# A change to a kernel

A Trainium2 kernel in raw Bass. Each change is traced through the code before it is run; then its result is given, and at the end why.

## The inputs

From the reference program:

~~~python
D_MODEL = 1024
BATCH = 1
SEQ = 512
DEPTH = 1
HEAD_DIM = 64
ATTN_WIDTH = D_MODEL // 2
N_ATTN_HEADS = ATTN_WIDTH // HEAD_DIM
N_KV_HEADS = 2
KV_WIDTH = N_KV_HEADS * HEAD_DIM
WINDOW = 128
BLOCK = 128
ROPE_THETA = 500000.0
ROTARY_DIM = HEAD_DIM // 4
POOL_WINDOWS = (2, 4, 8, 16)
N_POOL_GROUPS = len(POOL_WINDOWS)
POOL_WIDTH = D_MODEL // 2
POOL_GROUP_WIDTH = POOL_WIDTH // N_POOL_GROUPS
MIX_WIDTH = ATTN_WIDTH + POOL_WIDTH
IN_WIDTH = ATTN_WIDTH + 2 * KV_WIDTH + POOL_WIDTH
D_FF = 2816
EPS = 1e-6
DEPTH_2 = 2
CHUNK = 64
ROPE_THETA_2 = 10000.0
A_Q_HEADS = (D_MODEL // 2) // HEAD_DIM
A_KV_HEADS = A_Q_HEADS // 4
A_WINDOW = 128
A_PREV_CHUNKS = A_WINDOW // CHUNK
B_KEY_DIM = 128
B_VAL_DIM = 128
B_HEADS = (D_MODEL // 2) // B_VAL_DIM
B_BLOCK = 32
C_HEADS = D_MODEL // HEAD_DIM
C_PREV_CHUNKS = 8
REL_CLIP = 128
CONV_WIDTH = 3
A_Q_DIM = A_Q_HEADS * HEAD_DIM
A_KV_DIM = A_KV_HEADS * HEAD_DIM
B_QK_DIM = B_HEADS * B_KEY_DIM
B_V_DIM = B_HEADS * B_VAL_DIM
def setup_inputs(seed=0):
    out = dict(first_inputs(seed))
    for name, value in second_inputs(seed + 1).items():
        if name != "x":
            out[name + "_2"] = value
    return out
def setup_inputs(seed=0):
    import zlib
    import numpy as np
    out = dict(_drawn_inputs(seed))
    spreads = {}
    factors = {'sink_logits': 64.0, 'even_sinks_2': 64.0, 'hgrn_norm_w_2': 7.749, 'ffn_conv_b_2': 3.335}
    for name, (base, spread) in spreads.items():
        noise = np.random.default_rng([zlib.crc32(name.encode()), seed]).standard_normal(out[name].shape)
        drawn = base * np.exp(spread * noise) if base else spread * noise
        out[name] = jnp.asarray(drawn.astype(out[name].dtype))
    for name, factor in factors.items():
        out[name] = (out[name] * factor).astype(out[name].dtype)
    return out
~~~

## The kernel

This version passes the check below. Parts that the changes do not touch are left out, as marked.

~~~python
import concourse.bass as bass
import numpy as np
from concourse import mybir
from contextlib import ExitStack
F32 = mybir.dt.float32
F32R = mybir.dt.float32r
U32 = mybir.dt.uint32
ALU = mybir.AluOpType
ACT = mybir.ActivationFunctionType
P = 128
T = 512
D = 1024
KD = D // P
# ... lines 14 to 24 left out
PAIR = 2 * KD * P
# ... lines 26 to 42 left out
class Stage:
    def __init__(self, name, kind, pairs, groups, evac, first=0, lead=0):
        self.name, self.kind, self.pairs, self.groups, self.evac = name, kind, pairs, groups, evac
        self.first, self.lead = first, lead
        self.woven = evac in ("stream", "split", "weave", "weave_add", "weave_hold")
    def tile_ends(self):
# ... lines 49 to 51 left out
        return [self.lead + KD * (j + 1) for j in range(self.groups)] if self.woven else []
STAGES = [
# ... lines 54 to 58 left out
    Stage("in3", "in", 12, 16, "stream", lead=64), Stage("out3", "in", KD // 2, 2 * KD, "split", first=4),
# ... lines 60 to 64 left out
    _s.q0, _s.g0, _s.p0 = _q, _g, _p
# ... lines 66 to 93 left out
    if step < 2 * KD or step >= 2 * KD * pairs or step % 4:
        return None
    return first.q0 + step // (2 * KD) + 1, step % (2 * KD) // 4
PIECED = [p[0] for a, b in WOVEN for g in range(2 * KD * (BY[a].pairs + BY[b].pairs))
# ... lines 98 to 104 stand in the diff
        eng.wait_ge(sem, count)
def chunk(t, m, width=T):
    if isinstance(m, int):
        return t[:, m * width:(m + 1) * width]
    return t[:, bass.ds(m * width, width)]
def column(t, c):
    return t[:, c:c + 1] if isinstance(c, int) else t[:, bass.ds(c, 1)]
def repeat(eng, n, body, first=0, last=0):
# ... lines 113 to 124 left out
def build(nc, x_t, vecs, weights, mixer_consts, pool_tab, small_consts, pool_w, sinks, rel_bias, out_t, scratch, skew, stop=None):
# ... lines 126 to 128 left out
    with ExitStack() as ctx:
        base = nc.sbuf_base
        place = [(base + 31) // 32 * 32]
        ROOM = T * 4
        def at(name, shape, dt, offset):
            return nc.alloc_sbuf_tensor_at(name, shape, dt, offset=offset)
        def new(name, words, dt=F32):
            t = at(name, [P, words], dt, place[0])
            place[0] += (words * 4 + 31) // 32 * 32
            return t
        def sem(name):
            return ctx.enter_context(nc.semaphore(name))
        act_at = place[0]
        act = new("act", 2 * KF * T, F32R)
        x_at = place[0]
        x_split = new("x_split", 2 * KD * T, F32R)
        h = new("h", KD * T)
        raw = new("raw", 2 * PAIR)
        w_hi = new("w_hi", 2 * PAIR, F32R)
# ... lines 148 to 153 stand in the diff
        sq = new("sq", 2 * T)
        ssum = new("ssum", T)
        rstd = new("rstd", T)
        vec = new("vec", NVEC)
# ... lines 158 to 160 left out
        arena_words = (place[0] - base + 3) // 4
        ctx.enter_context(nc.sbuf_tensor("arena", [P, arena_words], F32))
        ident, mean_d, mean_head = small[:, 0:P], small[:, P:2 * P], small[:, 2 * P:3 * P]
        proj = at("proj", [P, 24 * T], F32, act_at)
        mconst = at("mconst", [P, 3 * T], F32, act_at + 24 * ROOM)
# ... lines 166 to 170 left out
        squares = at("squares", [P, KD * T], F32, act_at)
        open_hi = at("open_hi", [P, PAIR], F32R, act_at + 8 * ROOM)
        open_lo = at("open_lo", [P, PAIR], F32R, act_at + 12 * ROOM)
        y = at("y", [P, KD * T], F32, x_at)
        up_at = lambda n, words, k: at(n, [P, words], F32, act_at + k * ROOM)
        pool_at = act_at + 14 * ROOM
        pw = at("pw", [P, 4 * P], F32, pool_at)
        ptab = at("ptab", [P, 4 * TAIL], F32, pool_at + ROOM)
        csum = at("csum", [P, T + 1 + 2 * PAD], F32, pool_at + 6 * ROOM)
        pool_e = at("pool_e", [P, T + 1], F32, pool_at + 8 * ROOM)
        PLACE = [list(range(10)), [0, 1, 2, 3, 20, 21, 22, 23, 4, 16, 5, 17, 6, 18, 7, 19, 0, 8, 9, 1, 10, 11]]
        g_vtok = [up_at("g_vtok0", T, 10), up_at("g_vtok1", T, 2)]
        g_swap = [up_at("g_swap0", T, 11), up_at("g_swap1", T, 3)]
        g_exps = [up_at("g_exps0", 4 * T, 16), up_at("g_exps1", 4 * T, 12)]
        g_turned = [[up_at("g_turned00", 2 * T, 12), up_at("g_turned01", 2 * T, 20)],
                    [up_at("g_turned10", 2 * T, 4), up_at("g_turned11", 2 * T, 6)]]
        hf, hv, hq, hg = (proj[:, k * T:(k + 4) * T] for k in (0, 4, 16, 20))
# ... lines 188 to 194 stand in the diff
        biases = up_at("biases", 4 * T, 22)
        mask3 = up_at("mask3", P, 26)
        ps = ctx.enter_context(nc.psum_tensor("ps", [P, 8 * T], F32))
        bank = lambda b, n=1: ps[:, b * T:(b + n) * T]
        STATS_BANK, WARM_BANK = 4, 7
        SCORE_BANK, TURN_BANK = 4, 6
# ... lines 201 to 220 left out
        evacuated = sem("evacuated")
# ... lines 222 to 249 left out
        csum_done = sem("csum_done")
        csum_used = sem("csum_used")
        pool_diff = sem("pool_diff")
# ... lines 253 to 258 stand in the diff
        w_max = sem("w_max")
        w_probs = sem("w_probs")
        w_normed = sem("w_normed")
        w_turned = sem("w_turned")
# ... lines 263 to 315 left out
        def pool_gpsimd(eng):
            for g, w in enumerate(POOL_WINDOWS):
# ... lines 318 to 322 left out
                eng.tensor_tensor(pool_e[:, :], csum[:, PAD + half:PAD + half + T + 1], csum[:, PAD - half:PAD - half + T + 1],
                                  ALU.subtract).then_inc(csum_used, 1)
                eng.wait_ge(csum_used, g + 1)
                eng.tensor_tensor(pool_e[:, :], pool_e[:, :], ptab[:, g * TAIL:g * TAIL + T + 1], ALU.mult).then_inc(pool_step, 1)
                eng.wait_ge(pool_step, 2 * g + 1)
                eng.tensor_tensor(gated[:, :], pool_e[:, 0:T], pool_e[:, 1:T + 1], ALU.add).then_inc(pool_step, 1)
                eng.wait_ge(pool_step, 2 * g + 2)
                eng.tensor_tensor(own, gated[:, :], own, ALU.subtract).then_inc(pool_diff, 1)
        def skewed(hd):
            return skew[hd, 0:5 * P * P].rearrange("(p w) -> p w", w=5 * P)[:, P - 1:P - 1 + T]
        def bias_gpsimd(eng):
            for hd in range(16):
# ... lines 335 to 338 left out
                if hd >= 4:
                    eng.wait_ge(w_max, 8 * (hd // 2 - 1))
                eng.dma_start(own, skewed(hd)).then_inc(bias_landed[hd % 2], 16)
                eng.wait_ge(bias_landed[hd % 2], 16 * (hd // 2 + 1))
# ... lines 343 to 348 stand in the diff
                i, k = divmod(g - 1, st.first)
                return i, k, k == st.first - 1
            i, k = divmod(g - 1 - st.first * KD, KD - st.first)
            return KD + i, st.first + k, k == KD - st.first - 1
# ... lines 353 to 358 left out
        PARTS = ((0, 1), (2,), (3,))
        NPARTS = len(PARTS)
        STEPS = KD * NPARTS
        def blocks_of(u):
            c, s = divmod(u, NPARTS)
            own, at_ = [], 0
            for n in PARTS[s]:
                own.append((n, at_, (n + 1) * P))
                at_ += (n + 1) * P
            return c, s, own, at_
        def rows_up_to(u):
            c, s = divmod(u, NPARTS)
            return 2 * (NB * c + PARTS[s][0])
        def pair_bank(c):
            return bank(1 + c % 2 * 2)
        def weigh_at(u, hh):
            return chunk(weigh, u % 2 * 2 + hh)
        def turned_at(u):
            return turned[:, u % 2 * 2 * T:(u % 2 + 1) * 2 * T].rearrange("p (a t) -> p a t", a=2)
        def row_col(u, hh=0, n=1):
# ... lines 379 to 385 stand in the diff
                pe.wait_ge(w_normed, u + 1)
                if u >= 1:
                    pe.wait_ge(w_copied, u)
                for hh in range(2):
# ... lines 390 to 411 stand in the diff
                pe.wait_ge(w_copied, u + 1)
                if s == 0 and c >= 2:
                    pe.wait_ge(w_mix, c - 1)
                for n, at_, w in own:
                    for j in range(n + 1):
                        for hh in range(2):
                            vc = (c // 4 * NB + j) * T + c % 4 * P + 64 * hh
                            ins = pe.matmul(pair_bank(c)[64 * hh:64 * hh + 64, n * P:(n + 1) * P], v_tok[:, vc:vc + 64],
                                            turned_at(u)[:, hh, at_ + j * P:at_ + (j + 1) * P], start=j == 0, stop=j == n)
                ins.then_inc(w_weighed, 1)
        def slot_act(eng, i):
            u = i - 2
            if 0 <= u < STEPS:
                w = blocks_of(u)[3]
                eng.wait_ge(w_turned, u + 1)
# ... lines 427 to 429 left out
                eng.activation(turned_at(u)[:, :, 0:w], both[:, :, 0:w], ACT.Copy).then_inc(w_copied, 1)
            c, s = divmod(i - 6, NPARTS)
            if s == 0 and 0 <= c < KD:
                eng.wait_ge(w_weighed, NPARTS * (c + 1))
                eng.activation(chunk(mix_hi, c), pair_bank(c), ACT.Copy).then_inc(w_mix_hi, 1)
            if 0 <= i < STEPS:
                c, s, own, _ = blocks_of(i)
                for part, (n, at_, w) in enumerate(own):
                    for hh in range(2):
                        eng.wait_ge(w_max, rows_up_to(i) + 2 * part + hh + 1)
# ... lines 440 to 445 stand in the diff
                c, s, own, _ = blocks_of(u)
                rows = 2 * len(own)
                eng.wait_ge(w_probs, rows_up_to(u) + rows)
                link(eng.reciprocal(INV[:, part_col(u, n=rows)], ROW[:, part_col(u, n=rows)]))
                for part, (n, at_, w) in enumerate(own):
                    for hh in range(2):
                        p = weigh_at(u, hh)[:, at_:at_ + w]
                        ins = eng.tensor_scalar(p, p, INV[:, part_col(u, part, hh)], None, ALU.mult)
                ins.then_inc(w_normed, 1)
# ... lines 455 to 467 stand in the diff
            if s == 0 and 0 <= c < KD:
                eng.wait_ge(w_mix_hi, c + 1)
                eng.tensor_tensor(chunk(mix_lo, c), pair_bank(c), chunk(mix_hi, c).bitcast(F32), ALU.subtract).then_inc(w_mix, 1)
        GPARTS = (((0,), (1,), (2,), (3,)), ((0, 1), (2,), (3,)))
        GSTEPS = [4 * len(p) for p in GPARTS]
        def grouped_blocks(a, u):
            c, s = divmod(u, len(GPARTS[a]))
            own, at_, keys = [], 0, 0
            for n in GPARTS[a][s]:
                lo, hi = max(0, n - ATTENTIONS[a]["back"]), min(NB - 1, n + ATTENTIONS[a]["ahead"])
                own.append((n, lo, hi, at_, (hi - lo + 1) * P))
                at_ += (hi - lo + 1) * P + 1
# ... lines 480 to 484 left out
        def grouped_col(u, part=0, hh=0, n=1):
            return slice(4 * (u % 4) + 2 * part + hh, 4 * (u % 4) + 2 * part + hh + n)
# ... lines 487 to 496 left out
        def grouped_pe(pe, a, i):
            u0 = a * GSTEPS[0]
            u = i - 2
            if 0 <= u < GSTEPS[a]:
                c, s, own, _ = grouped_blocks(a, u)
# ... lines 502 to 504 left out
                for hh in range(2):
                    to = 0
                    for n, lo, hi, at_, w in own:
                        for j in range(hi - lo + 1):
                            ins = pe.transpose(bank(TURN_BANK + hh)[:, to:to + P], exps_at(a, u, hh)[:, at_ + j * P:at_ + (j + 1) * P], ident)
                            to += P
                ins.then_inc(g_turned_ps, 1)
            if 0 <= i < GSTEPS[a]:
                c, s, own, _ = grouped_blocks(a, i)
# ... lines 514 to 519 left out
                for n, lo, hi, at_, w in own:
                    for hh in range(2):
                        rows = slice(64 * hh, 64 * hh + 64)
                        keys = tile_at(a, KEYS[a]) if hh == c // 2 else g_swap[a]
                        ins = pe.matmul(bank(SCORE_BANK + hh)[:, to:to + w], tile_at(a, ROPED[a][1 + c])[rows, n * P:(n + 1) * P],
                                        keys[rows, lo * P:(hi + 1) * P], start=True, stop=True)
# ... lines 526 to 528 left out
            if 0 <= u < GSTEPS[a]:
                c, s, own, _ = grouped_blocks(a, u)
# ... lines 531 to 536 left out
                for n, lo, hi, at_, w in own:
# ... lines 538 to 547 left out
        def grouped_act(eng, a, i):
            u0 = a * GSTEPS[0]
            u = i - 2
            if 0 <= u < GSTEPS[a]:
# ... lines 552 to 556 left out
                eng.activation(g_turned_at(a, u)[:, :, 0:w], both[:, :, 0:w], ACT.Copy).then_inc(g_copied, 1)
            c = mixed_at(a, i)
            if c is not None:
                eng.wait_ge(g_weighed, u0 + len(GPARTS[a]) * (c + 1))
                eng.activation(chunk(mix_hi, c), pair_bank(c), ACT.Copy).then_inc(mix_hi_ready, 1)
            if 0 <= i < GSTEPS[a]:
                c, s, own, _ = grouped_blocks(a, i)
                for part, (n, lo, hi, at_, w) in enumerate(own):
                    for hh in range(2):
                        eng.wait_ge(g_max, grouped_rows(a, i) + 2 * part + hh + 1)
                        p = exps_at(a, i, hh)[:, at_:at_ + w + 1]
                        eng.activation(p, p, ACT.Exp, bias=NEG[:, grouped_col(i, part, hh)], scale=-1.0,
                                       accum_out=ROW[:, grouped_col(i, part, hh)]).then_inc(g_exped, 1)
        def grouped_dve(eng, a, i, link):
            u0 = a * GSTEPS[0]
            u = i - 1
            if 0 <= u < GSTEPS[a]:
                c, s, own, _ = grouped_blocks(a, u)
                rows = 2 * len(own)
                eng.wait_ge(g_exped, grouped_rows(a, u) + rows)
                link(eng.reciprocal(INV[:, grouped_col(u, n=rows)], ROW[:, grouped_col(u, n=rows)]))
                for part, (n, lo, hi, at_, w) in enumerate(own):
                    for hh in range(2):
                        p = exps_at(a, u, hh)[:, at_:at_ + w]
                        ins = eng.tensor_scalar(p, p, INV[:, grouped_col(u, part, hh)], None, ALU.mult)
                ins.then_inc(g_normed, 1)
            if 0 <= i < GSTEPS[a]:
                c, s, own, _ = grouped_blocks(a, i)
                eng.wait_ge(g_scores, u0 + i + 1)
                to = 0
                for part, (n, lo, hi, at_, w) in enumerate(own):
                    for hh in range(2):
                        k = 8 * a + 2 * c + hh
                        eng.tensor_copy(exps_at(a, i, hh)[:, at_ + w:at_ + w + 1], neg_sink[:, k:k + 1])
                        eng.tensor_tensor_reduce(out=exps_at(a, i, hh)[:, at_:at_ + w], in0=bank(SCORE_BANK + hh)[:, to:to + w],
                                                 in1=key_bias(n, lo, hi - lo + 1), scale=-0.125, scalar=neg_sink[:, k:k + 1],
                                                 op0=ALU.add, op1=ALU.min, accum_out=NEG[:, grouped_col(i, part, hh)]).then_inc(g_max, 1)
                    to += w
            c = mixed_at(a, i)
            if c is not None:
                eng.wait_ge(mix_hi_ready, KD * a + 4 + c + 1)
                eng.tensor_tensor(chunk(mix_lo, c), pair_bank(c), chunk(mix_hi, c).bitcast(F32), ALU.subtract).then_inc(mix_ready, 1)
# ... lines 599 to 604 left out
        def rope_dve(eng, a, j):
# ... lines 606 to 610 left out
            eng.tensor_tensor(prod[:, :], bank(2 * ((st.g0 + j) % 2)), sin, ALU.mult).then_inc(g_rope_read, 1)
            eng.tensor_tensor(up[:, :], tile_at(a, j), cos, ALU.mult).then_inc(rope_cos, 1)
# ... lines 613 to 625 left out
        def hgrn_pe(pe, g):
# ... lines 627 to 642 left out
            if 0 <= hd < 4 and e == 14:
# ... lines 644 to 646 left out
                for b in range(NHB - 1):
                    n, r = divmod(b, 4)
                    w = slice(hd * T + n * P, hd * T + (n + 1) * P)
                    rows = slice(32 * r, 32 * r + 32)
# ... lines 651 to 683 left out
        def hgrn_act(eng, g):
# ... lines 685 to 705 left out
            if 0 <= hd < 4 and e == 7:
                eng.wait_ge(hg_tp, 2 * hd + 1)
                eng.activation(chunk(hf, hd), bank(O_BANK), ACT.Copy).then_inc(hg_tb, 1)
            if 0 <= hd < 4 and e == 13:
                eng.wait_ge(hg_tp, 2 * hd + 2)
                eng.activation(chunk(hv, hd), bank(O_BANK), ACT.Copy).then_inc(hg_ta, 1)
# ... lines 712 to 722 left out
            if 0 <= hd < 4 and e == 15:
                eng.wait_ge(hg_gated, hd + 1)
                eng.activation(chunk(mix_hi, 4 + hd), chunk(hg, hd), ACT.Copy).then_inc(mix_hi_ready, 1)
        def hgrn_begin_dve(eng, link):
# ... lines 727 to 730 left out
            eng.tensor_tensor(lb_m[:, 4:8], lb1, lb_s[:, 0:4], ALU.subtract).then_inc(lb_ready, 1)
# ... lines 732 to 735 left out
        def hgrn_dve(eng, g, link):
# ... lines 737 to 743 left out
            if g == 38:
# ... lines 745 to 749 left out
                eng.tensor_scalar(hk[:, :], hf, -1.0, 1.0, ALU.mult, ALU.add).then_inc(hg_f, 1)
# ... lines 751 to 757 left out
            if g == 57:
                eng.wait_ge(hg_cum, 1)
                cum = hc[:, :].rearrange("p (b l) -> p b l", l=HGRN_BLOCK)
                eng.tensor_tensor(hf.rearrange("p (b l) -> p b l", l=HGRN_BLOCK),
                                  cum[:, :, HGRN_BLOCK - 1:HGRN_BLOCK].to_broadcast([P, 4 * NHB, HGRN_BLOCK]), cum,
                                  ALU.subtract).then_inc(hg_diff, 1)
            if g == 66:
                eng.wait_ge(hg_exp, 2)
                eng.tensor_copy(decay, he[:, HGRN_BLOCK - 1::HGRN_BLOCK])
                eng.tensor_tensor(hf, hk[:, :], hf, ALU.mult).then_inc(hg_kend, 1)
# ... lines 768 to 770 left out
            for hd in range(4):
                at_ = 64 + 2 * KD * hd
                if g in (at_ + 15, at_ + 17):
# ... lines 774 to 777 left out
                    for b in range(8) if g == at_ + 15 else range(8, NHB - 1):
# ... lines 779 to 783 left out
                        else:
                            eng.wait_ge(hg_state, (NHB - 1) * hd + b)
                            eng.scalar_tensor_tensor(to, state[hd % 2][:, state_col(b)], decay[:, NHB * hd + b:NHB * hd + b + 1], add,
                                                     ALU.mult, ALU.add).then_inc(hg_state, 1)
            hd, e = divmod(g - 80, 2 * KD)
            if 0 <= hd < 4 and e == 0:
                eng.wait_ge(evacuated, BY["in2"].g0 + 2 * hd + 10)
                eng.tensor_tensor(chunk(hq, hd), chunk(hq, hd), chunk(he, hd), ALU.mult).then_inc(hg_q, 1)
# ... lines 792 to 800 left out
            if 0 <= hd < 4 and e == 11:
# ... lines 802 to 805 left out
                eng.tensor_tensor(o_norm[:, :].rearrange("p (n v) -> p n v", v=P), bank(O_BANK).rearrange("p (n v) -> p n v", v=P),
                                  h_inv[:, :, None].to_broadcast([P, NB, P]), ALU.mult).then_inc(hg_on, 1)
            if 0 <= hd < 4 and e == 14:
                eng.wait_ge(hg_turned, hd + 1)
                eng.wait_ge(hg_sig, 2)
                eng.scalar_tensor_tensor(chunk(hg, hd), bank(S_BANK), column(vec, COL["hgrn_norm_w_2"] + hd), chunk(hg, hd),
                                         ALU.mult, ALU.mult).then_inc(hg_gated, 1)
# ... lines 813 to 854 left out
        def _(sp):
# ... lines 856 to 902 left out
        def _(pe):
# ... lines 904 to 1043 left out
            def value_product(st, pair, kk, n):
                q, k, first = st.q0 + pair, 4 * (pair % 2) + kk, 2 * ((st.g0 + 1) % 2)
                b = ((6, 7, 2 - first, 3 - first), (first, first + 1, 5, 6))[pair // 2][n]
                at_ = q % 2 * PAIR + kk * T
                return product(b, chunk(x_split, k)[:, n * P:(n + 1) * P], chunk(x_split, KD + k)[:, n * P:(n + 1) * P],
                               w_hi[:, at_:at_ + T], w_lo[:, at_:at_ + T], k == 0, k == KD - 1)
            def values_pe(st):
# ... lines 1051 to 1069 left out
                for pair in range(1, 4):
                    for kk in range(4):
                        for n in range(NB):
# ... lines 1073 to 1081 left out
                            if pair == 2 and kk == 0 and n == NB - 1:
                                pe.wait_ge(w_v_done, 1)
# ... lines 1084 to 1104 left out
            def stream_pe(pe, st):
                values_pe(st)
                for g in range(st.lead + 1, IN3_STEPS + 1):
# ... lines 1108 to 1111 left out
                    if k == 0 and j < 2:
                        pe.wait_ge(w_v_done, (3, 5)[j])
# ... lines 1114 to 1287 left out
        def round_weights(eng, q, i, per):
# ... lines 1289 to 1293 left out
            eng.activation(w_hi[:, w], raw[:, w], ACT.Copy).then_inc(hi_rounded, 1)
        def round_piece(eng, piece):
            if piece:
# ... lines 1297 to 1301 left out
                eng.activation(w_hi[:, w], raw[:, w], ACT.Copy).then_inc(hi_piece, 1)
# ... lines 1303 to 1310 left out
        def rest_weights(eng, q, i, per):
# ... lines 1312 to 1315 left out
            eng.tensor_tensor(w_lo[:, w], raw[:, w], w_hi[:, w].bitcast(F32), ALU.subtract).then_inc(lo_rounded, 1)
# ... lines 1317 to 1332 left out
        def round_x(eng, n, m, col):
            eng.activation(chunk(x_split, m), chunk(h, m), ACT.Copy, scale=column(vec, col + m)).then_inc(x_hi_ready, 1)
        def rest_x(eng, n, m, col):
            wait(eng, x_hi_ready, KD * n + m + 1)
            eng.scalar_tensor_tensor(chunk(x_split, KD + m), chunk(h, m), column(vec, col + m),
                                     chunk(x_split, m).bitcast(F32), ALU.mult, ALU.subtract).then_inc(x_ready, 1)
        @block.scalar
        def _(eng):
# ... lines 1341 to 1371 left out
            def break_out_act(st, bar):
                q = st.q0 + st.pairs
                for m in range(KD):
                    if m < 3:
                        round_piece(eng, (q - 1, m + 1))
                    elif m < 7:
                        if m == 3:
                            eng.wait_ge(raw_landed[q % 2], 16 * (q // 2 + 1))
                        eng.activation(open_piece(open_hi, m - 3), k_piece(raw, q, m - 3), ACT.Copy)\
# ... lines 1381 to 1388 left out
            def next_weights_piece(st, q, p):
# ... lines 1390 to 1392 left out
                eng.activation(next_piece(w_hi, st, q + 1, p), next_piece(raw, st, q + 1, p), ACT.Copy)\
# ... lines 1394 to 1429 left out
            def break_act(st, bar):
# ... lines 1431 to 1433 left out
                for part in range(2):
                    eng.activation(last_part(w_hi, q - 1, part), last_part(raw, q - 1, part), ACT.Copy)\
                        .then_inc(hi_rounded if part else last_hi, 1)
# ... lines 1437 to 1439 left out
                if not ends:
                    eng.wait_ge(raw_landed[q % 2], 16 * (q // 2 + 1))
                    eng.activation(tile_half(w_hi, q, 1), tile_half(raw, q, 1), ACT.Copy).then_inc(tile1_hi, 1)
# ... lines 1443 to 1449 left out
                eng.activation(tile_half(w_hi, q, 0), tile_half(raw, q, 0), ACT.Copy).then_inc(hi_rounded, 1)
                chunks_act(st, bar, q)
            eng.wait_ge(vec_landed, 16)
            eng.activation(tiny[:, 250:251], vec[:, 0:1], ACT.Copy)
            for j in range(X_LOADS):
                last = j == X_LOADS - 1
                eng.wait_ge(raw_landed[0] if last else first_landed[j], 16)
                eng.activation(first_piece(w_hi, j), first_piece(raw, j), ACT.Copy).then_inc(hi_rounded if last else first_hi, 1)
# ... lines 1458 to 1463 left out
            for st in stages:
                if st.name in IN:
                    a = IN.index(st.name)
                    end = KD * st.groups
                    for g in range(1, end + 1):
                        if g == (7, 26)[a]:
                            root(st.stat)
                        if a == 0 and g in (25, 33, 41, 49):
                            p = (g - 25) // KD
                            eng.wait_ge(pool_ps, p + 1)
                            eng.activation(chunk(mix_hi, 4 + p), bank(4 + p), ACT.Copy, scale=column(vec, COL["pool_scale"] + p))\
# ... lines 1475 to 1482 left out
                        if g == end - 14:
                            eng.wait_ge(g_v_ps, a + 1)
                            eng.activation(g_vtok[a][:, :], pair_bank(0), ACT.Copy).then_inc(g_v_done, 1)
# ... lines 1486 to 1488 left out
                if st.name in OUT:
                    a = OUT.index(st.name)
                    for g in range(1, KD * KD // (2 if a else 1) + 1):
# ... lines 1492 to 1495 left out
                        i, _, end = split_block(st, g)
# ... lines 1497 to 1503 left out
                    continue
                if st.name == "in3":
                    for g in range(1, IN3_STEPS + 1):
# ... lines 1507 to 1512 stand in the diff
                            fh, n = g // 61, (g - 29) % NB
                            if n == NB - 1:
                                eng.wait_ge(pair_done, st.q0 + 2 * fh + 2)
                            else:
                                eng.wait_ge(w_v_ps, 3 * fh + n + 1)
                            eng.wait_ge(inv_ready, st.stat + 1)
                            first = 2 * ((st.g0 + 1) % 2)
                            b = ((6, 7, 2 - first, 3 - first), (first, first + 1, 5, 6))[fh][n]
# ... lines 1521 to 1526 stand in the diff
                        round_piece(eng, pieces_at(IN3, OUT3, IN3_STEPS + g))
                    break_out_act(st, BARRIERS[st.name])
                    continue
# ... lines 1530 to 1544 left out
                def pair_step(i, s, per, st=st, f0=f0):
                    f = s + 2 * i
                    if st.evac in ("silu", "conv"):
                        next_weights(i, s, per)
                        wait(eng, gate_ready, f0 + 1 + f)
                        eng.activation(gated[:, :], gate[:, :], ACT.Silu if st.evac == "silu" else ACT.Gelu)\
                            .then_inc(gated_ready, 1)
                    if st.evac in ("add", "hold"):
# ... lines 1553 to 1556 left out
                        for k, m in enumerate(ms):
# ... lines 1558 to 1565 left out
                    if st.evac in ("silu", "conv"):
                        wait_act(eng, prod_ready, f0 + 1 + f)
                        eng.activation(chunk(act, f), prod[:, :], ACT.Copy).then_inc(prod_hi, 1)
# ... lines 1569 to 1587 left out
        def _(eng):
# ... lines 1589 to 1597 left out
            def evacuate_half(st, hf):
# ... lines 1599 to 1604 left out
                if st.evac == "add":
                    to = half_chunk(h, KD - 1, hf)
                    ins = eng.scalar_tensor_tensor(to, own, st.factor, to, ALU.mult, ALU.add)
# ... lines 1608 to 1636 left out
            def scale_half(st, bar, m, hf):
# ... lines 1638 to 1643 left out
                if bar["kind"] == "final":
                    own = half_chunk(h, m, hf)
                    eng.scalar_tensor_tensor(own, own, column(vec, bar["col"] + m), inv_half(st, hf), ALU.mult, ALU.mult)\
# ... lines 1647 to 1659 left out
                eng.scalar_tensor_tensor(product_at[:, cols(hf)], half_chunk(y, m, hf), column(vec, bar["col"] + m),
                                         inv_half(st, hf), ALU.mult, ALU.mult).then_inc(scaled_ready if hf else a_scaled, 1)
# ... lines 1662 to 1735 left out
            def break_dve(st, bar):
                q, n = st.q0 + st.pairs, DOWNS.index(st.name)
                eng.wait_ge(last_hi, n + 1)
                eng.tensor_tensor(last_part(w_lo, q - 1, 0), last_part(raw, q - 1, 0), last_part(w_hi, q - 1, 0).bitcast(F32),
                                  ALU.subtract).then_inc(last_lo, 1)
                eng.wait_ge(pair_done, q - 2)
                own = bank(2 * ((st.g0 + KD - 2) % 2))
                if st.evac == "add":
                    to = chunk(h, KD - 2)
                    eng.scalar_tensor_tensor(to, own, st.factor, to, ALU.mult, ALU.add).then_inc(evacuated, 1)
# ... lines 1746 to 1748 left out
                eng.tensor_tensor(last_part(w_lo, q - 1, 1), last_part(raw, q - 1, 1), last_part(w_hi, q - 1, 1).bitcast(F32),
                                  ALU.subtract).then_inc(lo_rounded, 1)
# ... lines 1751 to 1766 left out
                for m in range(KD + 2):
                    if m < KD:
                        scale_half(st, bar, m, 0)
                    if m == 1:
                        eng.wait_ge(hi_rounded, whole_rounds(q))
                        eng.tensor_tensor(tile_half(w_lo, q, 0), tile_half(raw, q, 0), tile_half(w_hi, q, 0).bitcast(F32),
                                          ALU.subtract).then_inc(lo_rounded, 1)
# ... lines 1774 to 1785 left out
            for j in range(X_LOADS):
# ... lines 1787 to 1791 left out
                eng.tensor_tensor(first_piece(w_lo, j), first_piece(raw, j), first_piece(w_hi, j).bitcast(F32), ALU.subtract)\
# ... lines 1793 to 1797 left out
            for st in stages:
                if st.name in IN:
# ... lines 1800 to 1803 left out
                    for g in range(1, end + 1):
# ... lines 1805 to 1807 left out
                        if g == (8, 31)[a]:
                            if a == 0:
# ... lines 1810 to 1812 left out
                                link(eng.tensor_scalar(neg_sink, sink_col, -1.0, None, ALU.mult))
                                eng.memset(gate[:, :], 1.0)
# ... lines 1815 to 1817 left out
                            eng.tensor_copy(rstd[:, :], bank(STATS_BANK)).then_inc(rstd_ready, 1)
# ... lines 1819 to 1821 left out
                        if g % KD == 0 and (a == 0 or g >= 4 * KD):
                            for j in (0, 1, 2, 3) if a and g == 4 * KD else (g // KD - 1,):
                                wait_tile(eng, st, j)
                                b = {2: TURN_BANK, 3: TURN_BANK + 1, 4: 3}.get(j if a else 0, 2 * ((st.g0 + j) % 2))
                                eng.tensor_tensor(tile_at(a, j), bank(b), rstd[:, :], ALU.mult).then_inc(evacuated, 1)
# ... lines 1827 to 1830 left out
                        if a == 0 and g in (26, 34, 42, 50):
                            p = (g - 26) // KD
                            eng.wait_ge(mix_hi_ready, p + 1)
                            eng.scalar_tensor_tensor(chunk(mix_lo, 4 + p), bank(4 + p), column(vec, COL["pool_scale"] + p),
                                                     chunk(mix_hi, 4 + p).bitcast(F32), ALU.mult, ALU.subtract).then_inc(mix_ready, 1)
# ... lines 1836 to 1844 left out
                if st.name in OUT:
                    a = OUT.index(st.name)
                    link(eng.memset(ssum[:, :], 0.0))
                    for g in range(1, KD * KD // (2 if a else 1) + 1):
                        grouped_dve(eng, a, slot_at(a, KD * INS[a].groups + g), link)
                        i, _, end = split_block(st, g)
                        m = i % KD
                        if end:
# ... lines 1853 to 1856 left out
                            else:
                                if i >= KD:
                                    eng.wait_ge(evacuated, st.g0 + m + 1)
                                eng.scalar_tensor_tensor(chunk(h, m), own, st.factor, chunk(h, m), ALU.mult, ALU.add).then_inc(evacuated, 1)
# ... lines 1861 to 1875 left out
                if st.name == "in3":
                    for g in range(1, IN3_STEPS + 1):
                        if g in SLOTS:
                            slot_dve(eng, SLOTS[g], link)
# ... lines 1880 to 1882 left out
                        if g == 31:
                            eng.wait_ge(spread, st.stat + 1)
                            eng.tensor_copy(rstd[:, :], bank(STATS_BANK)).then_inc(rstd_ready, 1)
                            eng.wait_ge(rstd_ready, 6)
# ... lines 1887 to 1900 stand in the diff
                            eng.tensor_copy(chunk(y, i), bank(2 * ((st.g0 + i) % 2))).then_inc(evacuated, 1)
                        rest_piece(eng, pieces_at(IN3, OUT3, IN3_STEPS + g - 2))
                    break_out_dve(st, BARRIERS[st.name])
                    continue
                if st.kind == "in" and st.evac in ("silu", "conv", "project"):
                    rest_weights(eng, st.q0 + 2, 0, 0)
                    inverse(st.stat)
                    eng.tensor_copy(rstd[:, :], bank(STATS_BANK)).then_inc(rstd_ready, 1)
# ... lines 1909 to 1925 left out
                def pair_step(i, s, per, st=st, f0=f0, conv0=conv0, layer=layer):
# ... lines 1927 to 1931 left out
                    if st.evac in ("silu", "conv"):
                        wait(eng, pair_done, done)
                        if st.evac == "silu":
                            eng.tensor_tensor(gate[:, :], bank(b), rstd[:, :], ALU.mult).then_inc(gate_ready, 1)
                            eng.tensor_tensor(up[:, :], bank(b + 1), rstd[:, :], ALU.mult).then_inc(evacuated, 1)
                        else:
                            eng.tensor_tensor(shifted[:, 2:], bank(b), rstd[:, :], ALU.mult).then_inc(u_ready, 1)
                            eng.tensor_tensor(up[:, :], bank(b + 1), rstd[:, :], ALU.mult).then_inc(evacuated, 1)
# ... lines 1940 to 1943 left out
                            eng.tensor_scalar(prod[:, :], shifted[:, 2:], tap[2], cb, ALU.mult, ALU.add)\
                                .then_inc(conv_a, 1)
                            wait(eng, conv_a, conv0 + 1 + f)
                            eng.scalar_tensor_tensor(gate[:, :], shifted[:, 1:T + 1], tap[1], prod[:, :], ALU.mult, ALU.add)\
                                .then_inc(conv_b, 1)
                            wait(eng, conv_b, conv0 + 1 + f)
                            eng.scalar_tensor_tensor(gate[:, :], shifted[:, 0:T], tap[0], gate[:, :], ALU.mult, ALU.add)\
# ... lines 1951 to 1954 left out
                        eng.tensor_tensor(prod[:, :], gated[:, :], up[:, :], ALU.mult).then_inc(prod_ready, 1)
                    elif st.evac == "project":
# ... lines 1957 to 1959 left out
                        eng.tensor_tensor(out, both, rstd[:, None, :].to_broadcast([P, 2, T]), ALU.mult)\
                            .then_inc(evacuated, 1)
                    elif st.kind == "in" or s % 2:
                        wait_act(eng, pair_done, done)
                        ms = [2 * s + 4 * i, 2 * s + 1 + 4 * i] if st.kind == "in" else [s // 2 + 2 * i]
                        for k, m in enumerate(ms):
                            if st.evac == "add":
                                ins = eng.scalar_tensor_tensor(chunk(h, m), bank(b + k), st.factor, chunk(h, m), ALU.mult, ALU.add)
# ... lines 1968 to 1970 left out
                        for k, m in enumerate(ms):
# ... lines 1972 to 1976 left out
                    if st.evac in ("silu", "conv"):
                        wait(eng, prod_hi, f0 + 1 + f)
                        eng.tensor_tensor(chunk(act, KF + f), prod[:, :], chunk(act, f).bitcast(F32), ALU.subtract)\
# ... lines 1980 to 1999 left out
        def _(eng):
# ... lines 2001 to 2011 left out
            for st in stages:
# ... lines 2013 to 2025 left out
                if st.name in HALVED and BARRIERS[st.name]["kind"] == "post":
                    bar, n = BARRIERS[st.name], HALVED.index(st.name)
                    tail = bar["x_index"] is None
                    for hf in range(2):
                        for m in (0, 1, 3, 4, 6, 7) if tail else range(KD):
# ... lines 2031 to 2036 left out
                            eng.tensor_tensor(own, own, (gate, gated)[m % (3 if tail else 2)][:, cols(hf)], ALU.add).then_inc(done, 1)
# ... lines 2038 to 2137 left out
~~~

## The check

Each version is built for the chip and then run in the instruction-level simulator with its race detector on. The run must end, and the outputs must be finite and agree with the reference within bounds. A version can fail by a data race, a semaphore race, a deadlock, NaN or inf, wrong values, a read of memory that it has not written, or a refusal by the build. The simulator fills memory that was never written with NaN and refuses most reads of bytes that still belong to an earlier tile.

## Change 1, to the kernel above

~~~diff
--- before.py
+++ after.py
@@ -98,7 +98,7 @@
           for p in [pieces_at(BY[a], BY[b], g)] if p and p[1] == 0]
 def whole_rounds(q):
     return q + 1 - sum(p <= q for p in PIECED)
-SLOTS = {84 + 16 * i // 3 if i < 21 else 196 + 28 * (i - 21) // 6: i for i in range(28)}
+SLOTS = {86 + 16 * i // 3 if i < 21 else 198 + 26 * (i - 21) // 6: i for i in range(28)}
 ATTENTIONS = [dict(back=1, ahead=1), dict(back=1, ahead=0)]
 def wait(eng, sem, count):
     if not isinstance(count, int) or count > 0:
@@ -148,6 +148,7 @@
         w_lo = new("w_lo", 2 * PAIR, F32R)
         gate = new("gate", T)
         gated = new("gated", T)
+        up_ring_at = place[0]
         up = new("up", T)
         prod = new("prod", T)
         shifted = new("shifted", T + 2)
@@ -188,7 +189,9 @@
         hk, he, hc = up_at("hk", 4 * T, 4), up_at("he", 4 * T, 8), up_at("hc", 4 * T, 12)
         state = [up_at("state0", 4 * T, 28), up_at("state1", 4 * T, 36)]
         s_t, reset, o_norm, o_sq = sq, gated, gate, prod
-        ring = up_at("ring", 6 * T, 0)
+        up_ring = at("up_ring", [P, T], F32R, up_ring_at)
+        ring_hi = [act[:, k * T:(k + 1) * T] for k in range(4)]
+        ring_lo = [act[:, 4 * T:5 * T], act[:, 5 * T:6 * T], act[:, 27 * T:28 * T], up_ring[:, :]]
         v_tok = up_at("v_tok", 8 * T, 6)
         weigh = up_at("weigh", 4 * T, 14)
         turned = up_at("turned", 4 * T, 18)
@@ -253,6 +256,9 @@
         pool_ps = sem("pool_ps")
         bias_landed = [sem(f"bias_landed{k}") for k in range(2)]
         part_done = sem("part_done")
+        qk_hi = sem("qk_hi")
+        q_lo = sem("q_lo")
+        k_lo = sem("k_lo")
         w_v_ps = sem("w_v_ps")
         w_v_done = sem("w_v_done")
         w_scores = sem("w_scores")
@@ -343,6 +349,8 @@
                 eng.tensor_scalar(own, own, 8.0, None, ALU.mult).then_inc(bias_scaled, 1)
                 eng.wait_ge(bias_scaled, hd + 1)
                 eng.tensor_tensor(own[:, 3 * P:T], own[:, 3 * P:T], mask3[:, :], ALU.add).then_inc(bias_ready, 1)
+                if hd % 2:
+                    query_rest(eng, hd // 2)
         IN3, OUT3 = BY["in3"], BY["out3"]
         def split_block(st, g):
             if g <= st.first * KD:
@@ -379,7 +387,29 @@
             return slice(2 * (u % 4) + hh, 2 * (u % 4) + hh + n)
         def part_col(u, part=0, hh=0, n=1):
             return slice(4 * (u % 4) + 2 * part + hh, 4 * (u % 4) + 2 * part + hh + n)
+        def score_at(part):
+            return 2 * P * part
+        def scaled_at(j):
+            return (gate, gated)[j % 2][:, :]
         def slot_pe(pe, i):
+            if 0 <= i < STEPS:
+                c, s, own, _ = blocks_of(i)
+                if i == 0:
+                    pe.wait_ge(w_v_done, KD)
+                if s == 0:
+                    pe.wait_ge(q_lo, c + 1)
+                    pe.wait_ge(k_lo, c + 1)
+                if i >= 1:
+                    pe.wait_ge(w_max, rows_up_to(i))
+                q, k = 2 * c % 4, (2 * c + 1) % 4
+                for part, (n, _, w) in enumerate(own):
+                    at_, w = score_at(part), max(w, 2 * P)
+                    for p, (own_q, own_k) in enumerate(((ring_hi[q], ring_hi[k]), (ring_hi[q], ring_lo[k]), (ring_lo[q], ring_hi[k]))):
+                        for hh in range(2):
+                            rows = slice(64 * hh, 64 * hh + 64)
+                            ins = pe.matmul(bank(SCORE_BANK + hh)[:, at_:at_ + w], own_q[rows, n * P:(n + 1) * P], own_k[rows, 0:w],
+                                            start=p == 0, stop=p == 2)
+                ins.then_inc(w_scores, 1)
             u = i - 2
             if 0 <= u < STEPS:
                 w = blocks_of(u)[3]
@@ -390,22 +420,6 @@
                     for j in range(w // P):
                         ins = pe.transpose(bank(TURN_BANK + hh)[:, j * P:(j + 1) * P], weigh_at(u, hh)[:, j * P:(j + 1) * P], ident)
                 ins.then_inc(w_turned, 1)
-            if 0 <= i < STEPS:
-                c, s, own, _ = blocks_of(i)
-                if i == 0:
-                    pe.wait_ge(w_v_done, KD)
-                if s == 0:
-                    pe.wait_ge(evacuated, IN3.g0 + 2 * c + 2)
-                if i >= 1:
-                    pe.wait_ge(w_max, rows_up_to(i))
-                ks = (2 * c + 1) % 6 * T
-                for n, at_, w in own:
-                    qs = 2 * c % 6 * T + n * P
-                    for hh in range(2):
-                        rows = slice(64 * hh, 64 * hh + 64)
-                        ins = pe.matmul(bank(SCORE_BANK + hh)[:, at_:at_ + w], ring[rows, qs:qs + P], ring[rows, ks:ks + w],
-                                        start=True, stop=True)
-                ins.then_inc(w_scores, 1)
             u = i - 3
             if 0 <= u < STEPS:
                 c, s, own, _ = blocks_of(u)
@@ -440,6 +454,19 @@
                         eng.activation(weigh_at(i, hh)[:, at_:at_ + w], weigh_at(i, hh)[:, at_:at_ + w], ACT.Exp,
                                        bias=NEG[:, part_col(i, part, hh)], scale=-1.0,
                                        accum_out=ROW[:, part_col(i, part, hh)]).then_inc(w_probs, 1)
+        def scaled_hi(eng, j):
+            eng.wait_ge(evacuated, IN3.g0 + j + 1)
+            if j >= 4:
+                eng.wait_ge(w_scores, NPARTS * (j // 2 - 1))
+            eng.activation(ring_hi[j % 4], scaled_at(j), ACT.Copy).then_inc(qk_hi, 1)
+        def key_rest(eng, c):
+            j = 2 * c + 1
+            eng.wait_ge(qk_hi, j + 1)
+            eng.tensor_tensor(ring_lo[j % 4], scaled_at(j), ring_hi[j % 4].bitcast(F32), ALU.subtract).then_inc(k_lo, 1)
+        def query_rest(eng, c):
+            j = 2 * c
+            eng.wait_ge(qk_hi, j + 1)
+            eng.tensor_tensor(ring_lo[j % 4], scaled_at(j), ring_hi[j % 4].bitcast(F32), ALU.subtract).then_inc(q_lo, 1)
         def slot_dve(eng, i, link):
             u = i - 1
             if 0 <= u < STEPS:
@@ -455,13 +482,16 @@
             if 0 <= i < STEPS:
                 c, s, own, _ = blocks_of(i)
                 eng.wait_ge(w_scores, i + 1)
+                if i >= 2:
+                    eng.wait_ge(w_turned, i - 1)
                 for part, (n, at_, w) in enumerate(own):
                     for hh in range(2):
                         if s == 0 and part == 0:
                             eng.wait_ge(bias_ready, 2 * c + hh + 1)
                         off = (NB - 1 - n) * P
                         bias = chunk(biases, c % 2 * 2 + hh)
-                        eng.tensor_tensor_reduce(out=weigh_at(i, hh)[:, at_:at_ + w], in0=bank(SCORE_BANK + hh)[:, at_:at_ + w],
+                        eng.tensor_tensor_reduce(out=weigh_at(i, hh)[:, at_:at_ + w],
+                                                 in0=bank(SCORE_BANK + hh)[:, score_at(part):score_at(part) + w],
                                                  in1=bias[:, off:off + w], scale=-0.125, scalar=3e38, op0=ALU.add, op1=ALU.min,
                                                  accum_out=NEG[:, part_col(i, part, hh)]).then_inc(w_max, 1)
             c, s = divmod(i - 6, NPARTS)
@@ -1507,6 +1537,8 @@
                         if g in SLOTS:
                             slot_act(eng, SLOTS[g])
                         round_piece(eng, pieces_at(IN3, OUT3, g))
+                        if g > st.lead + KD and g % KD == 1:
+                            scaled_hi(eng, (g - st.lead) // KD - 1)
                         if g == 26:
                             root(st.stat)
                         if 29 <= g <= 32 or 61 <= g <= 64:
@@ -1521,6 +1553,7 @@
                             eng.activation(chunk(v_tok, NB * fh + n), bank(b), ACT.Copy, scale=inv4[:, n:n + 1]).then_inc(w_v_done, 1)
                     continue
                 if st.name == "out3":
+                    scaled_hi(eng, 2 * KD - 1)
                     for g in range(1, KD * KD // 2 + 1):
                         if IN3_STEPS + g in SLOTS:
                             slot_act(eng, SLOTS[IN3_STEPS + g])
@@ -1887,14 +1920,20 @@
                         if g % KD == 0 and g > st.lead:
                             j = (g - st.lead) // KD - 1
                             wait_tile(eng, st, j)
-                            eng.tensor_tensor(chunk(ring, j % 6), bank(2 * ((st.g0 + j) % 2)), rstd[:, :], ALU.mult).then_inc(evacuated, 1)
+                            if j >= 2 and j % 2 == 0:
+                                eng.wait_ge(q_lo, j // 2)
+                            eng.tensor_tensor(scaled_at(j), bank(2 * ((st.g0 + j) % 2)), rstd[:, :], ALU.mult).then_inc(evacuated, 1)
                         rest_piece(eng, pieces_at(IN3, OUT3, g - 2))
+                        if g > st.lead + KD and g % (2 * KD) == 2:
+                            key_rest(eng, (g - st.lead) // (2 * KD) - 1)
                     continue
                 if st.name == "out3":
                     link(eng.memset(ssum[:, :], 0.0))
                     for g in range(1, KD * KD // 2 + 1):
                         if IN3_STEPS + g in SLOTS:
                             slot_dve(eng, SLOTS[IN3_STEPS + g], link)
+                        if g == 2:
+                            key_rest(eng, KD - 1)
                         i, _, end = split_block(st, g)
                         if end:
                             wait_tile(eng, st, i)
~~~

### Trace

1. The diff, in order.
- `SLOTS`: first trip at 86 instead of 84, tail 198 + 26·(i−21)//6.
- `up_ring_at` records the offset of `up`; `up_ring` is an F32R alias of it.
- `ring` (act chunks 0–5) goes. `ring_hi` is act chunks 0–3; `ring_lo` is act chunks 4, 5, 27 and `up`.
- Three semaphores: `qk_hi`, `q_lo`, `k_lo`.
- GpSimd gets `query_rest` after each odd head.
- `slot_pe`: scores move before the transposes, become three F32R products, part offset 256·part, width at least 256.
- New helpers on ACT, DVE and GpSimd. The `slot_dve` maximum gains a `w_turned` wait and reads at `score_at(part)`.
- ACT in3/out3 call `scaled_hi`; DVE scales into `gate`/`gated` and calls `key_rest`.

2. Slots. i=0,1,2 give 86, 91, 96; i=3 gives 102; i=20 gives 192; i=21..27 give 198, 202, 206, 211, 215, 219, 224. `lead=64` plus 16 groups of 8 gives 192 steps, so 224 is out3 step 32, the last of `KD * KD // 2`. All 28 keys are distinct and inside the loops. The last mix (i=27, c=7) still falls inside.

3. Do the helper indices match the tiles? Tile j is scaled by DVE at g=72+8j. ACT at g=73 gives (9)//8−1=0, g=81 gives 1, g=185 gives 14; j=15 comes at the start of out3. DVE `key_rest` needs g%16==2 and g>72: g=82 gives 18//16−1=0, g=98 gives 1, g=178 gives 6; c=7 comes at out3 step 2. Every j and c is covered once, in order, so `qk_hi >= j + 1` means what it says.

4. Overwriting `gate` and `gated`. Tile 2 goes to `gate` at g=88 after `q_lo >= 1`; `query_rest(0)` itself waited for `qk_hi >= 1`, so both the ACT and the GpSimd readers are finished. Tile 14 waits `q_lo >= 7`, which covers c=6. For odd j there is no new wait: tile 3 overwrites `gated` at g=96. Its readers are ACT `scaled_hi(1)` and DVE `key_rest(0)` at g=82, which waited `qk_hi >= 2`. The ACT read is finished, and the DVE read is covered by the chain `k_lo`, PE slot 0's scores, DVE slot 0's `w_scores` wait at g=86, so reads precede the write.

5. Same-engine read after write: `key_rest` reads `gated`, which DVE wrote. The Trainium skill's VectorE page says the drain alone does not make that safe. Here `qk_hi` follows ACT's wait on `evacuated`, a completion increment of that very write. The chain supplies the order.

6. Ring slot reuse. `scaled_hi(4)` waits `w_scores >= 3`: group 0, steps 0–2, reader of `ring_hi[0]` and `[1]`. j=5 also waits 3, j=6 waits 6, j=15 waits 18 (groups 0–5), and j=15 reuses j=11 of group 5. The low halves follow `qk_hi`, hence the same wait: `ring_lo[0]` at j=4 comes after group 0's reads. None is overwritten early.

7. Could the GpSimd placement deadlock? `query_rest(c)` follows bias heads 2c and 2c+1, which for c≥2 wait `w_max >= 8*(c-1)`, the DVE steps up to 3(c−1)−1. PE slot 3c needs `q_lo >= c+1`. For c=2 this needs DVE steps 0–2, at 86–96, well before slot 6 at g=118. DVE tile 6 (g=120) needs `q_lo >= 3`, again steps 0–2. Tile 14 (g=184) needs `query_rest(6)`, so `w_max >= 40`, steps up to 14 at g=160. Last: PE slot 21 (198) needs `key_rest(7)` at 194, ACT `scaled_hi(15)` at 193, and `w_max >= 48`, step 17 at 176. Slot 0 at 86 needs tile 1 (80), rounding at 81, rest at 82. All supplies precede their demands in each queue. The start of the bias loop is left out, but DVE step 0 already needed both head biases.

8. The moved scores. Removing transposes from before them drops an implied order: `w_scores i+1` used to cover the transposes of step i−2, which read `weigh` half i%2. The new DVE wait `w_turned >= i-1` restores it exactly. Can it cycle? Those transposes sit in PE slot i behind scores i. They need `w_normed >= i-1`, from DVE slot i−1, and `w_copied >= i-2`, from ACT slot i−1. Scores i need `w_max >= rows_up_to(i)`, from DVE slot i−1. No dependency points at DVE slot i.

9. PSUM. In s=0, n=0 takes columns 0–255 (128 widened to 256) and n=1 takes 256–511. Widths 384 and 512 start at 0. Everything stays in banks 4 and 5. Each part's three products run start, middle, stop before the next part starts; `start` clears bits, not data, so part 0's sums survive. DVE reads 128 columns at 0 and 256 at 256, matching. The two row tiles, hh=0 and hh=1, use different banks, which the PSUM page requires. Bank 5 served value products and bank 4 the statistics; `w_v_done >= 8` is kept, and the q tile could not exist without `rstd`.

10. Does widening read unwritten keys? `own_k[rows, 0:256]` lies inside a fully written 512-column tile. `weigh` keeps its compact `at_`, so later readers are unaffected.

11. Who else owns the bytes? Act chunks 6–13 are `v_tok`, 14–17 `weigh`, 18–21 `turned`, 22–25 `biases`, and `mask3` takes 128 words of chunk 26; 27 is clear, and `state0` begins at 28. The placement of `mix_hi` and `mix_lo` is left out. `mconst` ends at 27 as well. `up`, `gate` and `gated` are used by feed-forward and barrier code. The previous barrier's GpSimd adds feed `h` and so `x_split`, before tile 0 exists. After in3, out3's break can write them only after DVE slots, whose `w_scores` wait covers the last ring reads and, through `q_lo`, `query_rest(7)`.

12. Operand legality. Ring operands are written as F32R by ACT, DVE and GpSimd and subtracted through `.bitcast(F32)`, the pattern `rest_x` uses. GpSimd touches SBUF only: `gate`, act and `ring_lo`; no PSUM. The Trainium skill does not say whether an F32R output from GpSimd is refused; that is residual risk, as is F32R with 64 contraction rows. `up_ring` is `[P, T]` at an aligned existing offset, adding no bytes. The new semaphores add three; the total is left out.

13. Values: q_hi·k_hi + q_hi·k_lo + q_lo·k_hi drops only the low·low term, like the weight products. The scale −0.125 and the bias are unchanged.

14. Weighing: no fault is found. The riskiest access is DVE writing `weigh` in step i beside transposes of step i−2, closed by `eng.wait_ge(w_turned, i - 1)`; next is the overwrite of `gate`, closed by the `q_lo` wait. Remaining doubt lies in left-out users of chunk 27 or `up` and in build rules for F32R. The forecast is a pass.

Verdict before the run: it passes the check (chance of passing: 82 in 100).

### Result

The version passed the check. It also gave the right result on a Trainium2 chip.

## Why change 1 passed

A near version failed with a data race:

~~~text
RaceCondition: Single-core race (core 0)
WRITE(weigh_94) without proper synchronization with prior op READ(weigh_94) which is PE instruction #7194, but this WRITE is only synchronized with PE instructions through #7193.
Prior Instruction I-5432 :  PE Matmult wait:S[w_normed]>=1 out=[dt.float32@ps_set+3072:[[4096, 128], [1, 128]]] in=[dt.float32@small_64_set:[[384, 128], [1, 128]], dt.float32@weigh_94_set:[[2048, 128], [1, 128]]] start_tensor_calc=True stop_tensor_calc=True is_transpose=True tile_size=(128, 128) tile_position=(0, 0) 
[cut]
~~~

From that version to this one:

~~~diff
--- before.py
+++ after.py
@@ -483,4 +483,6 @@
                 c, s, own, _ = blocks_of(i)
                 eng.wait_ge(w_scores, i + 1)
+                if i >= 2:
+                    eng.wait_ge(w_turned, i - 1)
                 for part, (n, at_, w) in enumerate(own):
                     for hh in range(2):
~~~

The easiest place to break is the reuse of `weigh`. `weigh_at(u, hh)` picks its half by `u % 2`, so the DVE maximum of step i writes the half that the PE transposes of step i−2 read. Before the change, PE issued those transposes before the scores of step i, so `eng.wait_ge(w_scores, i + 1)` covered them too. The change puts the score block first in `slot_pe`; that wait then stops at a score matmul issued before the transposes.

The near version lacks `eng.wait_ge(w_turned, i - 1)`, and its message fits. PE #7194 is a transpose (`is_transpose=True`) that waits `w_normed` ≥ 1, so u = 0, in slot 2. Its output at `ps` +3072 is 6·512, the bank `TURN_BANK`. The write is ordered only through #7193, likely the last score matmul of step 2. The writer is not printed; it is likely the maximum of DVE step 2, which writes half 0.

With the new line, step 2 waits `w_turned` ≥ 1, which the last transpose of step 0 raises. No cycle follows: those transposes need `w_normed` from DVE slot i−1 and `w_copied` from ACT slot i−1. The rule that a write must be synchronised with the earlier read comes from the message; the counts come from the code.

The trace in hindsight. Step 8 decided it: it saw that moving the scores removed an implied order and closed the gap with the line the near version lacks. Steps 9 and 13 lean on left-out value and weight products, step 11 on left-out barrier code and `mix_hi` placement, and step 7 leaves the start of the bias loop open. The simulator pass settles for its run the doubts about semaphore room, the build's acceptance of F32R written by GpSimd and of 64-row F32R products, and other users of chunk 27 and `up`. The separate chip run gave the right result. The near version was not run on a chip as far as shown.

To carry over. When instructions are reordered within one engine's slot, recheck each semaphore wait that covered an earlier reader only through the old issue order, and count which instruction its increment now follows.
